# A change to a kernel

A Trainium2 kernel in raw Bass. Each change is traced through the code before it is run; then its result is given, and at the end why.

## The inputs

From the reference program:

~~~python
D_MODEL = 1024
BATCH = 1
SEQ = 512
DEPTH = 1
DEC_BATCH = 8
DEC_SEQ = 8
PAST_LEN = 1024
PAGE_SIZE = 128
N_HEADS = 16
N_KV_HEADS = 4
HEAD_DIM = D_MODEL // N_HEADS
GROUP = N_HEADS // N_KV_HEADS
WINDOW = 128
ATTN_BLOCK = WINDOW
D_ATTN = N_HEADS * HEAD_DIM
D_KV = N_KV_HEADS * HEAD_DIM
REC_HEADS = 8
REC_DK = 128
REC_DV = D_MODEL // REC_HEADS
D_REC_K = REC_HEADS * REC_DK
D_REC_V = REC_HEADS * REC_DV
REC_CHUNK = 64
D_FF = 4 * D_MODEL
N_MOD = 6
EPS = 1e-6
MASK_VALUE = -1e30
IN_SIZES = (D_ATTN, D_KV, D_KV, D_REC_K, D_REC_K, D_REC_V, D_REC_V, D_MODEL, D_MODEL)
IN_COLS = sum(IN_SIZES)
kernel_name = 'hybrid_swa_sink_alibi_hgrn2_adaln_step'
_drawn_inputs = setup_inputs
def setup_inputs(seed: int = 0) -> dict:
    key = jax.random.key(seed)
    ks = jax.random.split(key, 22)
    w_buf = min(WINDOW, PAST_LEN)
    def nrm(k, shape, scale):
        return jax.random.normal(k, shape, jnp.float32) * scale
    return {
        'x_prompt': nrm(ks[0], (BATCH, SEQ, D_MODEL), 1.0),
        'x_sample': nrm(ks[1], (DEC_BATCH, DEC_SEQ, D_MODEL), 1.0),
        'cache_win_k': nrm(ks[2], (DEPTH, DEC_BATCH, w_buf, N_KV_HEADS, HEAD_DIM), 1.0),
        'cache_win_v': nrm(ks[3], (DEPTH, DEC_BATCH, w_buf, N_KV_HEADS, HEAD_DIM), 1.0),
        'state_hgrn': nrm(ks[4], (DEPTH, DEC_BATCH, REC_HEADS, REC_DK, REC_DV), 0.3),
        'c_prompt': nrm(ks[5], (BATCH, D_MODEL), 1.0),
        'c_sample': nrm(ks[6], (DEC_BATCH, D_MODEL), 1.0),
        'norm_mix': 1.0 + nrm(ks[7], (DEPTH, D_MODEL), 0.02),
        'norm_mlp': 1.0 + nrm(ks[8], (DEPTH, D_MODEL), 0.02),
        'w_ada': nrm(ks[9], (DEPTH, D_MODEL, N_MOD * D_MODEL), 0.5 * D_MODEL ** -0.5),
        'b_ada': nrm(ks[10], (DEPTH, N_MOD * D_MODEL), 0.02),
        'w_in': nrm(ks[11], (DEPTH, D_MODEL, IN_COLS), D_MODEL ** -0.5),
        'attn_sinks': nrm(ks[12], (DEPTH, N_HEADS), 0.5),
        'hgrn_lb_logits': nrm(ks[13], (DEPTH, D_REC_K), 0.5),
        'hgrn_norm': 1.0 + nrm(ks[14], (DEPTH, D_REC_V), 0.02),
        'w_out': nrm(ks[15], (DEPTH, D_MODEL, D_MODEL), D_MODEL ** -0.5),
        'w_up': nrm(ks[16], (DEPTH, D_MODEL, D_FF), D_MODEL ** -0.5),
        'w_down': nrm(ks[17], (DEPTH, D_FF, D_MODEL), D_FF ** -0.5),
        'final_norm': 1.0 + nrm(ks[18], (D_MODEL,), 0.02),
    }
def setup_inputs(seed=0):
    import zlib
    import numpy as np
    out = dict(_drawn_inputs(seed))
    spreads = {}
    factors = {'state_hgrn': 8.0,
     'norm_mix': 2.82,
     'norm_mlp': 6.358,
     'attn_sinks': 29.853,
     'hgrn_norm': 8.0,
     'final_norm': 8.563}
    for name, (base, spread) in spreads.items():
        noise = np.random.default_rng([zlib.crc32(name.encode()), seed]).standard_normal(out[name].shape)
        drawn = base * np.exp(spread * noise) if base else spread * noise
        out[name] = __import__('jax').numpy.asarray(drawn.astype(out[name].dtype))
    for name, factor in factors.items():
        out[name] = (out[name] * factor).astype(out[name].dtype)
    return out
~~~

## The kernel

This version passes the check below. Parts that the changes do not touch are left out, as marked.

~~~python
import concourse.bass as bass
from concourse import mybir
from contextlib import ExitStack
F32 = mybir.dt.float32
F32R = mybir.dt.float32r
U8 = mybir.dt.uint8
ALU = mybir.AluOpType
ACT = mybir.ActivationFunctionType
AX = mybir.AxisListType
P = 128
DM = 1024
KT = DM // P
# ... lines 13 to 15 left out
TOK = SEQ + SMP
HALF = TOK // 2
# ... lines 18 to 24 left out
UC = 256
# ... lines 26 to 30 left out
MASK = (NL - 1) * HALF + TOK
# ... lines 32 to 40 left out
def units():
# ... lines 42 to 57 left out
    out += [("up", 0), ("up", 1)]
    for g in range(1, 8):
        out += [("up", 2 * g), ("up", 2 * g + 1), ("dn", 2 * g - 2), ("dn", 2 * g - 1)]
    return out + [("dn", 14), ("dn", 15)]
UNITS = units()
NTILES = dict(ada=1, v=5, ri=5, dn=4)
READER = dict(ada="dve", k="act", v="act", q="act", rf="act", ri="act", ga="act", gr="act", up="act",
              rq="tanh", rg="tanh", out="dve", dn="dve")
CHUNKS = dict(ada=1, v=2, ri=2, dn=2)
SUMMED = 4
CG = 32
FRONT = 8
ADA = [u for u, x in enumerate(UNITS) if x[0] == "ada"]
LATE = [u for u, x in enumerate(UNITS) if x[0] == "ada" and x[1] >= 20]
MID = [u for u in ADA if u >= FRONT and u not in LATE]
RING = [u for u in range(FRONT, len(UNITS)) if u not in ADA]
SLOT = {u: n % 2 for n, u in enumerate(RING)}
# ... lines 75 to 81 stand in the diff
WX = ["S3", "S2", "S4"]
TX = ["T2", "T1", "T3", "T4"]
class Tile:
    def __init__(self, t, u, kind, i, n, split, pair):
        self.t, self.u, self.kind, self.i, self.n, self.split, self.pair = t, u, kind, i, n, split, pair
        self.half = None
def halved(tiles_):
    out = tiles_[:-4]
    for x, h in [(x, h) for h in range(2) for x in tiles_[-4:]]:
        y = Tile(len(out), x.u, x.kind, x.i, x.n, x.split, (out[-1].pair + 1) % 2)
        y.half = h
        out.append(y)
    return out
def parts(x):
    if x.u in SEVEN:
        return 0 if x.n else len(PRODUCTS)
    return 1 if x.half is not None else CHUNKS.get(x.kind, 4)
def tiles():
    order, u = [], 0
    while u < len(UNITS):
        mine = [(u, n) for n in range(NTILES.get(UNITS[u][0], 2))]
# ... lines 103 to 107 left out
    out, splits, turn = [], [u for u, (kind, _) in enumerate(UNITS) if kind != "ada"], 0
    for u, n in order:
        kind, i = UNITS[u]
        split = None if kind == "ada" else splits.index(u)
        if u in MID:
            out.append(Tile(len(out), u, kind, i, n, split, (turn + 1) % 2))
        elif u < FRONT:
            out.append(Tile(len(out), u, kind, i, n, split, 4 + u % 4))
        elif kind == "v" and n < 2:
            out.append(Tile(len(out), u, kind, i, n, split, 2 + n))
        elif u in LATE:
            out.append(Tile(len(out), u, kind, i, n, split, 6 + i % 2))
        elif u in SEVEN:
            out.append(Tile(len(out), u, kind, i, n, split, 8 + n))
        else:
            out.append(Tile(len(out), u, kind, i, n, split, turn % 2))
            turn += 1
    return halved(out)
TILES = tiles()
SPLITS = [u for u, (kind, _) in enumerate(UNITS) if kind != "ada"]
CUTS = [len(PIECES) if u in SEVEN else 4 for u in SPLITS]
LAST = {u: max(x.t for x in TILES if x.u == u) for u in range(len(UNITS))}
FINAL = [x for x in TILES if x.kind == "dn" and x.i >= 14]
FINAL_K = [4 * (x.i - 14) + x.n for x in FINAL]
FINAL_COLS = {None: slice(0, TOK), 0: slice(0, 2 * P), 1: slice(2 * P, TOK)}
COPIES = [sum(2 - (x.half == 0) for x in FINAL[:j]) for j in range(len(FINAL) + 1)]
# ... lines 134 to 139 stand in the diff
def count_read(t, reader):
    if reader == "tanh":
        return TANH.index(t) + 1
    return sum(READER[x.kind] == reader for x in TILES[:t + 1])
PREP = 4
ORDER = [(hp, n) for hp in range(4) for n in range(TT)] + [(None, b) for b in range(NB)] + [(hp, n) for hp in range(4, 8) for n in range(TT)]
STEPS = PREP + len(ORDER)
AW = 2 * P + 2
def prep_slots():
    for s in range(PREP):
        yield [("a_score", s), ("a_max", s)]
def attention_slots():
    for s in range(PREP, STEPS + 3):
        ev = []
        if PREP + 1 <= s < STEPS + 1:
            ev += [("a_scale", s - 1)]
        if s < STEPS:
            ev += [("a_score", s), ("a_max", s)]
# ... lines 158 to 179 left out
def walk():
    first = {}
    for x in TILES:
        first.setdefault((x.kind, x.i), x.t)
    def spread(slots, begin, end):
        slots, chunks = list(slots), [(x.t, c) for x in TILES[begin:end] if x.u not in MID for c in range(parts(x))]
        for n, ev in enumerate(slots):
# ... lines 187 to 192 left out
        return x.kind in ("q", "rq") and first["q", 1] <= x.t < first["ga", 0]
    yield ("front",)
    k_tile = TILES[first["k", 0]]
    late = [x for x in TILES if x.u in LATE]
# ... lines 197 to 202 left out
    pairs = [TILES[p:p + 2] for p in range(0, FRONT, 2)]
# ... lines 204 to 211 left out
    yield ("load", AFTER[SPLITS[0]])
# ... lines 213 to 233 left out
    for x in TILES[FRONT:]:
# ... lines 235 to 242 left out
        if x.kind == "up" and x.i == 0 and x.n == 0:
            yield ("hi", x.split + 1)
            yield ("lo", x.split + 1, 0)
            yield ("finish_stats", 1)
            yield from product(late[0])
            yield from product(late[1])
            yield ("modulate", 1, 0)
            yield from sums(late[0])
            yield ("modulate", 1, 2)
            yield from sums(late[1])
        for c in range(parts(x)):
            if x is not k_tile or c == 3:
                yield ("mm", x, c)
            at_ = x.n * parts(x) + c
            if squared is not None and at_ == 0:
                yield ("low", squared, 0)
            elif squared is not None and at_ == 2:
# ... lines 260 to 264 left out
            if guest and c == 2:
                yield ("ada_sum", guest)
                yield ("evac", guest)
                if guest.u != MID[-1]:
                    yield ("load_mid", MID[MID.index(guest.u) + 1])
            if x.kind == "up" and x.i == 0 and x.n == 0 and c < 3:
                if c:
                    yield from sums(late[c + 1])
                if c < 2:
                    yield from product(late[c + 2])
                    yield ("modulate", 1, 2 * c + 4)
# ... lines 276 to 285 stand in the diff
                yield ("relu", squared)
            elif squared is not None and at_ == 1:
                yield ("squared", squared)
            if merging and c in (0, 2):
                yield ("merge", merging, c // 2)
                merging = None if c else merging
            at = x.n * parts(x) + c if x.half != 1 else 4
            if (x.kind, x.i) != ("up", 0) and x.split + 1 < len(SPLITS) and at < CUTS[x.split + 1]:
                if at == 0:
                    yield ("hi", x.split + 1)
                yield ("lo", x.split + 1, at)
                if at == CUTS[x.split + 1] - 1 and SPLITS[x.split + 1] in AFTER:
                    yield ("load", AFTER[SPLITS[x.split + 1]])
# ... lines 299 to 307 left out
        if x.u in SEVEN:
# ... lines 309 to 327 left out
        if x.kind == "rg":
            merging = x
            if x.t == LAST[x.u] and x.i == 3:
# ... lines 331 to 339 left out
        if x in FINAL:
            turning = FINAL.index(x)
# ... lines 342 to 348 left out
def program(nc, a, o):
# ... lines 350 to 352 left out
    with ctx:
# ... lines 354 to 365 left out
        part = [sb(f"part{i}", [P, UC]) for i in range(2)]
# ... lines 367 to 376 left out
        rb = sb("rb", [P, TOK])
        tmp = [sb(f"tmp{i}", [P, TOK]) for i in range(4)]
# ... lines 379 to 383 left out
        def stage(*tensors):
            st, out = ExitStack(), []
            for name, shape, *dt in tensors:
                out.append(sb(name, shape, *(dt or [F32]), st))
            st.close()
            return out
        ZS = [2 * TOK, 2 * TOK, 2 * TOK, 5 * UC]
        (xn, cn, cgate, vrow, *ada) = stage(
            ("xn", [P, TT + 1, DM]), ("cn", [NSEQ, DM]), ("cgate", [NSEQ, DM]), ("vrow", [NVEC, P]),
            *[(f"ada{i}", [P, UW]) for i in range(FRONT)])
        (xhat0,) = stage(("xhat0", [P, KT, TOK]))
        (Kc, levels_f, _, KcT, Qblk, _, Vc, biasP, dist, pr0, pr1, probsT, qT, kT, V, biasS, mid) = stage(
            ("Kc", [P, NB, KV * HD]), ("levels_f", [P, MASK]),
            ("gap0", [P, sum(ZS) - NB * KV * HD - MASK]),
            ("KcT", [P, NB, 2, P]), ("Qblk", [P, 2, NB, P]), ("gap1", [P, sum(ZS) - 4 * NB * P]),
            ("Vc", [P, NB, KV * HD]), ("biasP", [P, 2, AW]), ("dist", [P, 2, 2 * P]),
            ("pr0", [P, 2, AW]), ("pr1", [P, 2, AW]), ("probsT", [P, 512]),
            ("qT", [P, KT, TOK]), ("kT", [P, 4, TOK]), ("V", [P, TT + 1, KV * HD]), ("biasS", [P, P + 2 + 120]),
            ("mid", [P, UW]))
        probs = [pr0[:], pr1[:], rb[:, 0:2 * AW].rearrange("p (e c) -> p e c", e=2)]
        g_names = []
        for s in range(2):
            g_names += [(f"l{s}", [P, 2, TOK]), (f"kr{s}", [P, 2, TOK]), (f"qs{s}", [P, 2, TOK]), (f"rv{s}", [P, TT + 1, UC])]
        (l0, kr0, qs0, rv0, l1, kr1, qs1, rv1, orec, D, eD, qe0, qe1, ke0, ke1, att0, att1, osc, g0, g1, khT, S, S0, S1, vblk, qs_) = stage(
            *g_names, ("orec", [P, KT, TOK]), ("D", [P, TOK + QUADS]), ("eD", [P, TOK + QUADS]),
            ("qe0", [P, TOK + CG // 2]), ("qe1", [P, TOK + CG // 2]), ("ke0", [P, TOK + SMP]), ("ke1", [P, TOK + SMP]),
            ("att0", [P, TOK]), ("att1", [P, TOK]), ("osc", [P, TOK]), ("g0", [P, DECAY[P] + TT]), ("g1", [P, DECAY[P] + TT]),
            ("khT", [P, TT + 1, P]), ("S", [P, TT, P]), ("S0", [P, NB, P]), ("S1", [P, NB, P]), ("vblk", [SMP, NB // 2, P]), ("qs_", [P, 2, P]))
# ... lines 412 to 425 stand in the diff
        PS = ctx.enter_context(nc.psum_tensor("PS", [P, 8, 512], F32))
        A = [PS[:, 4 + i, :] for i in range(4)]
        s_const = sem("s_const")
        s_x = sem("s_x")
        s_cache, s_tables = sem("s_cache"), sem("s_tables")
        s_raw = [sem(f"s_raw{i}") for i in range(2)]
        s_spill = sem("s_spill")
        s_back = sem("s_back")
        s_s0 = sem("s_s0")
        s_state_out = sem("s_state_out")
        s_win = sem("s_win")
# ... lines 437 to 465 left out
        s_sq2, s_ahi, s_alo = sem("s_sq2"), sem("s_ahi"), sem("s_alo")
        s_tx, s_thi, s_tlo = sem("s_tx"), sem("s_thi"), sem("s_tlo")
        s_sum, s_prod, s_kept, s_freed, s_added, s_rhi, s_rlo = (sem(n) for n in ("s_sum", "s_prod", "s_kept", "s_freed", "s_added", "s_rhi", "s_rlo"))
# ... lines 469 to 474 left out
            def done(ins, s=None, by=1):
                s = own if s is None else s
                seen[s] = seen.get(s, 0) + by
                ins.then_inc(s, by)
                eng.wait_ge(s, seen[s])
            return done
        def pair_of(x):
            return PS[:, 2 * x.pair:2 * x.pair + 2, 0:HALF]
        def square(k):
            return tmp[k % 4] if k else rb
# ... lines 485 to 496 left out
        def weights(x, part, k, c0, cols=P):
            w = wR[split_index(x.split)]
            width = 512 if x.kind == "dn" else UC
            return w[:, part, k * width + c0:k * width + c0 + cols]
        def blocks(t, m, w):
            return t[:, 0:w].rearrange("p (a m) -> p a m", m=m)
        def decay(r, m, w):
            return G[r % 2][:, DECAY[m]:DECAY[m] + w // m].rearrange("p (a two) -> p a two", two=2)
        def cut(t, b):
            k, m = 4 * (int(b[1]) - 1), P * (int(b[0]) - 1)
            return t.rearrange("p (k c) -> p k c", c=UC)[:, k:k + 4, m:m + P]
        def columns(t):
            return t[:, 0:4 * P].rearrange("p (k c) -> p k c", c=P)
        def summed(b):
            return tmp[2 if b == "S3" else 3]
        def piece(n, b):
# ... lines 513 to 531 stand in the diff
            n = 2 * x.i + x.n
            return (n // 4 % 2) * 4 + n % 4
        def raw_loads(u):
            return sum(16 for v in RING if v <= u and SLOT[v] == SLOT[u])
        def sample(s):
            hp, b = ORDER[s - PREP]
            return b if hp is None else None
        def prompt_step(s):
            hp, n = ORDER[s - PREP]
            return hp, n, hp // 2, (0, 1) if n else (1,)
        block = ctx.enter_context(nc.Block())
        @block.sync
        def _(sp):
# ... lines 545 to 547 left out
            def load(u):
                kind, i = UNITS[u]
                if u in BEFORE:
                    sp.wait_ge(s_lo, cuts(SPLITS.index(BEFORE[u]) + 1))
                s = s_raw[SLOT[u]]
                dst = raw[SLOT[u]][:].rearrange("p (k c) -> p k c", c=UC)
                if kind == "dn":
                    g, half = divmod(i, 2)
                    src = a["w_down"][0][g * 512:(g + 1) * 512, half * 512:(half + 1) * 512]
                    dst = raw[SLOT[u]][:].rearrange("p (k c) -> p k c", c=512)
                elif kind == "out":
                    src = a["w_out"][0][:, i * UC:(i + 1) * UC]
                elif kind == "up":
# ... lines 561 to 564 left out
                sp.dma_start(dst, src.rearrange("(k p) c -> p k c", p=P)).then_inc(s, 16)
            def front_loads():
# ... lines 567 to 569 left out
                for u in range(FRONT):
                    at = UNITS[u][1] * UC
# ... lines 572 to 576 left out
            def load_mid(u):
                n = MID.index(u)
                sp.wait_ge(s_mm, LAST[MID[n - 1]] + 1 if n else FRONT)
                at = UNITS[u][1] * UC
# ... lines 581 to 596 left out
            for ev, *x in walk():
# ... lines 598 to 617 left out
                elif ev == "g_start":
                    r = x[0]
                    if r == 0:
                        sp.wait_ge(s_win, (2 + 2 * NB) * 16)
                        sp.wait_ge(s_otc, STEPS - PREP)
                        sp.wait_ge(s_mm, LAST[MID[-1]] + 1)
# ... lines 624 to 634 left out
                elif ev == "evac" and x[0].kind == "rg" and x[0].t == LAST[x[0].u] and x[0].i == 3:
# ... lines 636 to 640 left out
                    for i, u in enumerate(LATE):
                        at = UNITS[u][1] * UC
                        sp.dma_start(late[i][:].rearrange("p (k c) -> p k c", c=UC),
# ... lines 644 to 656 left out
        def _(pe):
# ... lines 658 to 678 left out
            def stats(n, half=None):
                if n == 2:
                    pe.wait_ge(s_acc, 2 * SUMMED + ADDED.index((half, SUMMED)) + 1)
# ... lines 682 to 684 left out
                    for k, src in [(0, rb)] + [(k, square(k)) for k in range(SUMMED + 1, KT)]:
                        if k:
                            j = max(j for j, x in enumerate(FINAL) if (x.half, FINAL_K[j]) == (half, k))
# ... lines 688 to 695 left out
                for k, src in [(0, rb)] + [(k, square(k)) for k in range(SUMMED + 1, KT)]:
                    if k:
                        pe.wait_ge(s_sq, n * KT + k + 1)
                    for h in range(2):
                        mm = pe.matmul(PS[:, stats_bank(n) + h, 0:HALF], ones[:], src[:, h * HALF:(h + 1) * HALF], start=(k == 0), stop=(k == KT - 1))
                mm.then_inc(s_stat, 1)
            def product(x, c):
                j = SEVEN.index(x.u)
                wa, tb, i, start = PRODUCTS[c]
                bank = bank_of(x, i)
                pe.wait_ge(s_lo, cuts(x.split, PIECES.index(wa) + 1))
                if j == 0 and c == 0:
                    pe.wait_ge(s_dve_free, count_read(LAST[LATE[-1]], "dve"))
# ... lines 709 to 716 stand in the diff
                elif c == 3:
                    if j:
                        pe.wait_ge(s_added, 3 * j)
                else:
# ... lines 721 to 727 stand in the diff
                    if tb in TX:
                        t = [tR[:, TX.index(tb), part, k * HALF:(k + 1) * HALF] for part in range(2)]
                    else:
                        kk, h = 4 * (int(tb[0]) - 1), int(tb[1]) - 1
                        t = [hR[:, part, (kk + k) * TOK + h * HALF:(kk + k) * TOK + (h + 1) * HALF] for part in range(2)]
                    for n, (l, r) in enumerate(((0, 0), (0, 1), (1, 0))):
                        mm = pe.matmul(bank[:, 0:HALF], w[l], t[r], start=(start and k == 0 and n == 0), stop=(k == 3 and n == 2), skip_group_check=True)
                if c == len(PRODUCTS) - 1:
                    mm.then_inc(s_mm, 2)
                else:
                    mm.then_inc(s_prod, 1)
            def tile_part(x, c):
                if x.u in SEVEN:
# ... lines 741 to 743 left out
                if c == 0:
                    y = FREED[x.t]
                    if y is not None:
                        reader = READER[y.kind]
                        pe.wait_ge(dict(act=s_act_free, dve=s_dve_free, tanh=s_tused)[reader], count_read(y.t, reader))
                    if x.kind == "ada" and x.u < FRONT:
                        pe.wait_ge(s_ada[x.u], 16)
                    elif x.u in LATE:
                        pe.wait_ge(s_late[LATE.index(x.u)], 16)
                    elif x.kind == "ada":
                        pe.wait_ge(s_mid, 16 * (MID.index(x.u) + 1))
                    elif x.n == 0:
                        pe.wait_ge(s_lo, cuts(x.split + 1))
                if x.kind == "ada":
                    w = ada[x.u] if x.u < FRONT else late[LATE.index(x.u)] if x.u in LATE else mid
# ... lines 759 to 763 left out
                if x.kind in ("v", "ri"):
                    for k in range(4 * c, 4 * c + 4):
                        lhs = [hR[:, part, k * TOK + x.n * P:k * TOK + (x.n + 1) * P] for part in range(2)]
                        for n, (l, w) in enumerate(((0, 0), (0, 1), (1, 0))):
# ... lines 768 to 772 left out
                if (x.kind, x.i) in JOINT:
# ... lines 774 to 776 left out
                    if c == 0 and y is not None:
                        pe.wait_ge(dict(act=s_act_free, dve=s_dve_free, tanh=s_tused)[READER[y.kind]], count_read(y.t, READER[y.kind]))
                    for k in (2 * c, 2 * c + 1):
                        pe.wait_ge(s_hlo, (KT if x.kind == "up" else 0) + k + 1)
                        for m in range(2):
                            for h in range(2):
                                for n, (w, r) in enumerate(((0, 0), (0, 1), (1, 0))):
                                    rhs = hR[:, r, k * TOK + h * HALF:k * TOK + (h + 1) * HALF]
                                    mm = pe.matmul(PS[:, 2 * ((x.pair + m) % 2) + h, 0:HALF], weights(x, w, k, m * P), rhs,
                                                   start=(k == 0 and n == 0), stop=(k == KT - 1 and n == 2))
                    if c == 3:
                        mm.then_inc(s_mm, 2)
                    return
                if x.half is not None:
                    h, ks, col = x.half, range(4), x.n * P
                elif x.kind == "dn":
                    h, ks, col = c, range(4), x.n * P
                else:
                    h, ks, col = c // 2, range(4 * (c % 2), 4 * (c % 2) + 4), x.n * P
                last = KT - 1 if x.kind != "dn" else 3
                for k in ks:
# ... lines 798 to 807 stand in the diff
                        if x.i == 0 and x.n == 0 and h == 0:
                            pe.wait_ge(s_mix, 2 * k + 2)
                        rhs = [actR[:, k, part, h * HALF:(h + 1) * HALF] for part in range(2)]
                    else:
                        rhs = [hR[:, part, k * TOK + h * HALF:k * TOK + (h + 1) * HALF] for part in range(2)]
                    for n, (w, r) in enumerate(((0, 0), (0, 1), (1, 0))):
                        size = HALF if x.half is None else FINAL_COLS[h].stop - FINAL_COLS[h].start
                        mm = pe.matmul(PS[:, 2 * x.pair + h, 0:size], weights(x, w, k, col), rhs[r],
                                       start=(k == 0 and n == 0), stop=(k == last and n == 2))
                if c == parts(x) - 1:
                    mm.then_inc(s_mm, 1)
            def ada_sum(x):
                n = ADA.index(x.u)
                pe.wait_ge(s_part, n + 1)
                for m in range(2):
                    mm = pe.matmul(ada_banks(x)[1][:, m * NSEQ:(m + 1) * NSEQ], part[n % 2][:, m * P:(m + 1) * P], collect[:], start=True, stop=True)
                mm.then_inc(s_asum, 1)
            def a_score(s):
                if s >= 1:
                    pe.wait_ge(s_max, s)
                if s < PREP:
                    if s == 0:
                        pe.wait_ge(s_cache, 2 * 16)
                        pe.wait_ge(s_dve_free, FRONT)
                        pe.wait_ge(s_act_free, count_read(LAST[UNITS.index(("v", 0))], "act"))
# ... lines 833 to 848 left out
                if hp % 2 == 0 and n == 0:
                    pe.wait_ge(s_act_free, count_read(LAST[UNITS.index(("q", hp // 2))], "act"))
# ... lines 851 to 897 left out
            def g_level(r, l):
# ... lines 899 to 916 left out
                if m < NT:
                    mm = pe.matmul(blocks(bank[:, SEQ // 2:HALF], m, SMP // 2), k[:, SEQ:TOK + SMP],
# ... lines 919 to 965 left out
            def g_norm(r):
                pe.wait_ge(s_osq, r + 1)
                for h in range(2):
                    mm = pe.matmul(A[2 + h][:, 0:HALF], ones[:], ATT[r % 2][:, h * HALF:(h + 1) * HALF], start=True, stop=True)
                mm.then_inc(s_ost, 1)
            def y_turn(j):
# ... lines 972 to 975 left out
                for n, i in enumerate(range(TT) if half is None else (2 * half, 2 * half + 1)):
# ... lines 977 to 1014 left out
        def _(act):
# ... lines 1016 to 1018 left out
                if not seen["logs"]:
                    act.preload_act_table_set("natural_log_exp_and_others")
                seen["logs"] = True
            def hi(n, q):
                u = SPLITS[n]
                if q == 0:
                    act.wait_ge(s_raw[SLOT[u]], raw_loads(u))
                    if n >= 2:
                        act.wait_ge(s_mm, LAST[SPLITS[n - 2]] + 1)
                if u in SEVEN:
                    b = PIECES[q]
# ... lines 1030 to 1036 stand in the diff
                cols = slice(q * UW // 4, (q + 1) * UW // 4)
                done(act.activation(wR[split_index(n)][:, 0, cols], raw[SLOT[u]][:, cols], ACT.Copy), s_hi)
            def halve(c):
                act.wait_ge(s_tx, c + 1)
                done(act.activation(tR[:, c, 0, :], tF[:, c, 1, :], ACT.Copy), s_thi)
            def seven(x, c):
                j = SEVEN.index(x.u)
                if c == 1:
                    return
                if c == 5:
                    act.wait_ge(s_added, 3 * j + 3)
                    done(act.activation(kept(x, 0)[:], kept(x, 0)[:], ACT.Relu))
                    squares_of(x, 0)
                    return
                if c == 6:
# ... lines 1052 to 1063 stand in the diff
                j = SEVEN.index(x.u)
                act.wait_ge(s_mm, x.t + 1)
                act.wait_ge(s_added, 3 * j + 2)
                done(act.activation(halves_of(x, 1)[0], bank_of(x, 0)[:, 0:HALF], ACT.Relu), s_freed)
                done(act.activation(halves_of(x, 1)[1], halves_of(x, 1)[1], ACT.Relu))
            def squares_of(x, n):
                i = 2 * x.i + n
                if i >= 8:
                    act.wait_ge(s_mm, LAST[UNITS.index(("dn", 2 * (i // 4 - 2) + 1))] + 1)
                t = kept(x, n)[:]
                done(act.activation(t, t, ACT.Square))
                done(act.activation(actR[:, i // 4 % 2 * 4 + i % 4, 0, :], t, ACT.Copy), s_rhi)
# ... lines 1076 to 1091 left out
            def last_squares(j):
# ... lines 1093 to 1096 left out
                if k > SUMMED:
                    act.wait_ge(s_acc, 2 * SUMMED + ADDED.index((None, k - 4)) + 1)
                if x.half != 0:
                    act.wait_ge(s_x2, KT + sum(y.half != 0 for y in FINAL[:j + 1]))
# ... lines 1101 to 1104 left out
            def rms(bank, size, signal):
                for h in range(2):
                    done(act.activation(rb[:, h * HALF:(h + 1) * HALF], PS[:, bank + h, 0:HALF], ACT.Ln, scale=1.0 / size, bias=eps[:, 0:1]))
                done(act.activation(rb[:], rb[:], ACT.Exp, scale=-0.5), signal)
# ... lines 1109 to 1124 left out
            def modulate(n, k0):
                sh, sc = (0, KT) if n == 0 else (3 * KT, 4 * KT)
                for k in (k0, k0 + 1):
# ... lines 1128 to 1131 left out
                    h = xhat1[:, k, :] if n else tmp[k % 4]
# ... lines 1133 to 1135 left out
            def evac(x):
                if READER[x.kind] == "dve":
# ... lines 1138 to 1140 left out
                if x.kind == "k":
                    done(act.activation(halves(kT[HD:P, 2 + x.n, :]), PS[0:HD, 2 * x.pair:2 * x.pair + 2, 0:HALF], ACT.Copy))
                    done(act.activation(halves(kT[0:HD, 2 + x.n, :]), PS[HD:P, 2 * x.pair:2 * x.pair + 2, 0:HALF], ACT.Copy))
# ... lines 1144 to 1146 left out
                elif x.kind in ("v", "ri"):
                    rows = P if x.n < TT else SMP
                    dst = V if x.kind == "v" else RV[x.i % 2]
                    done(act.activation(dst[0:rows, x.n, :], PS[0:rows, 2 * x.pair, 0:UC], ACT.Copy), s_act_free)
                elif x.kind == "rf":
# ... lines 1152 to 1155 left out
                        act.wait_ge(s_kr, n - 1)
                    done(act.activation(halves(tmp[x.n][:]), src, ACT.Sigmoid), s_act_free)
                    seen["logs"] = False
                    if x.n == 1:
                        logs_and_exps()
                elif x.kind in ("rq", "ga", "gr", "rg"):
                    n = seen["tanh"]
                    seen["tanh"] += 1
                    if n >= 2:
                        act.wait_ge(s_tused, n - 1)
                    s = s_act_free if x.kind in ("ga", "gr") else s_tanh
# ... lines 1167 to 1176 stand in the diff
                r = 2 * i + e
                logs_and_exps()
                if r >= 4:
                    act.wait_ge(s_D, r - 3)
                done(act.activation(L[i % 2][:, e, :], tmp[e][:], ACT.Ln, scale=omlb[:, r:r + 1], bias=lbe[:, r:r + 1]), s_ln)
            def a_exp(s):
                act.wait_ge(s_max, s + 1)
                m, p = small[:, s % 4], probs[s % 3]
                first, heads = (P - SMP, 1) if sample(s) is not None else (prompt_step(s)[3][0] * P, 2)
                for e in range(heads):
                    t = p[:, e, first:2 * P + 1]
# ... lines 1188 to 1228 left out
            def final(half):
                act.wait_ge(s_yc, COPIES[1 + max(j for j, x in enumerate(FINAL) if x.half == half)])
                for i in (2 * half + 1,):
                    done(act.activation(ysb[:, i, :], ysb[:, i, :], ACT.Copy, scale=rbt[:, i:i + 1]), s_y[i])
            for ev, *x in walk():
# ... lines 1234 to 1265 left out
                elif ev == "halve":
                    halve(*x)
# ... lines 1268 to 1276 left out
        def _(dve):
# ... lines 1278 to 1283 left out
            def front():
# ... lines 1285 to 1296 left out
                done(dve.tensor_tensor(lb[:], lo, lo, ALU.subtract), s_dve_front)
# ... lines 1298 to 1305 left out
                done(dve.tensor_tensor(lb[:], omlb[:], omlb[:], ALU.subtract))
# ... lines 1307 to 1315 left out
            def ada_part(x):
                n = ADA.index(x.u)
# ... lines 1318 to 1320 left out
                done(dve.tensor_copy(part[n % 2][:], ada_banks(x)[0]), s_part)
# ... lines 1322 to 1325 left out
            def modulate(n, k0):
                sh, sc = (0, KT) if n == 0 else (3 * KT, 4 * KT)
                def normalise(k):
                    if k < KT:
                        done(dve.tensor_tensor(xhat[n][:, k, :], xT[:, k, :], rb[:], ALU.mult), s_xr)
                if n == 0:
                    scale_vectors(0, k0)
                if k0 == 0:
                    dve.wait_ge(s_rb, n + 1)
                    if n:
                        dve.wait_ge(s_state_out, 32 * RH)
                        dve.wait_ge(s_mm, max(x.t for x in TILES if x.kind == "rg") + 1)
                    normalise(0)
                for k in (k0, k0 + 1):
                    if k >= 4 and n == 0:
                        dve.wait_ge(s_hlo, n * KT + k - 3)
                    hs = per_seq(xhat1[:, k, SEQ:TOK] if n else tmp[k % 4][:, SEQ:TOK])
# ... lines 1343 to 1345 left out
            def hi(n):
                u = SPLITS[n]
                dve.wait_ge(s_raw[SLOT[u]], raw_loads(u))
                done(dve.tensor_copy(wR[split_index(n)][:, 0, :], raw[SLOT[u]][:]), s_hi, 4)
            def lo(n, q):
                w = wR[split_index(n)]
                if n == 0:
                    done(dve.tensor_tensor(w[:, 1, :], raw[SLOT[SPLITS[n]]][:], w[:, 0, :].bitcast(F32), ALU.subtract), s_lo, 4)
                    return
                if SPLITS[n] in SEVEN:
                    sums(n, q)
                dve.wait_ge(s_hi, cuts(n, q + 1))
                if SPLITS[n] in SEVEN:
                    src, dst = piece(n, PIECES[q])
                    done(dve.tensor_tensor(dst[1], src, dst[0].bitcast(F32), ALU.subtract), s_lo)
                    return
                cols = slice(q * UW // 4, (q + 1) * UW // 4)
                done(dve.tensor_tensor(w[:, 1, cols], raw[SLOT[SPLITS[n]]][:, cols], w[:, 0, cols].bitcast(F32), ALU.subtract), s_lo)
            def combine():
                dve.wait_ge(s_hhi, 2 * KT)
                done(dve.tensor_tensor(combined("T1"), tokens_of("12"), tokens_of("11"), ALU.subtract))
                done(dve.tensor_tensor(combined("T2"), tokens_of("22"), combined("T1"), ALU.subtract))
                done(dve.tensor_tensor(combined("T4"), tokens_of("21"), combined("T2"), ALU.subtract), s_tx, 2)
                done(dve.tensor_tensor(combined("T3"), tokens_of("22"), tokens_of("12"), ALU.subtract), s_tx, 2)
            def halve(c):
                dve.wait_ge(s_thi, c + 1)
                done(dve.tensor_tensor(tR[:, c, 1, :], tF[:, c, 1, :], tR[:, c, 0, :].bitcast(F32), ALU.subtract), s_tlo)
            def sums(n, q):
                u = SPLITS[n]
                w = raw[SLOT[u]][:]
                one, three = columns(summed("S1")), columns(summed("S3"))
                if q == 0:
                    dve.wait_ge(s_raw[SLOT[u]], raw_loads(u))
                    done(dve.tensor_tensor(one, cut(w, "21"), cut(w, "22"), ALU.add), s_sum)
                    done(dve.tensor_tensor(three, cut(w, "11"), cut(w, "21"), ALU.subtract), s_sum)
                elif q == 3:
                    done(dve.tensor_tensor(one, one, cut(w, "11"), ALU.subtract), s_sum)
                elif q == 5:
                    done(dve.tensor_tensor(one, cut(w, "12"), one, ALU.subtract), s_sum)
            def seven(x, c):
                j = SEVEN.index(x.u)
                if c == 1:
                    to, add, copies = halves_of(x, 0)[0], bank_of(x, 1)[:, 0:HALF], 1
                elif c == 5:
# ... lines 1390 to 1392 left out
                    to, add, copies = halves_of(x, 0)[1], bank_of(x, 2)[:, 0:HALF], 2
# ... lines 1394 to 1398 left out
            def low(x, n):
                i = 2 * x.i + n
                dve.wait_ge(s_rhi, 2 * SEVEN.index(x.u) + n + 1)
                a_ = actR[:, i // 4 % 2 * 4 + i % 4]
                done(dve.tensor_tensor(a_[:, 1, :], kept(x, n)[:], a_[:, 0, :].bitcast(F32), ALU.subtract), s_rlo)
# ... lines 1404 to 1411 left out
            def residual(x, m, gate):
                b0_ = 2 * x.pair
                dve.wait_ge(s_mm, x.t + 1)
                cut = SEQ - HALF
                done(dve.scalar_tensor_tensor(xT[:, m, 0:HALF], PS[:, b0_, 0:HALF], mods[:, gate + m, 0:1], xT[:, m, 0:HALF], ALU.mult, ALU.add))
                done(dve.scalar_tensor_tensor(xT[:, m, HALF:SEQ], PS[:, b0_ + 1, 0:cut], mods[:, gate + m, 0:1], xT[:, m, HALF:SEQ], ALU.mult, ALU.add))
                done(dve.tensor_tensor(per_seq(tmp_s[:]), per_seq(PS[:, b0_ + 1, cut:HALF]), mod_s(gate + m), ALU.mult), s_dve_free)
# ... lines 1419 to 1421 left out
            def evac(x):
                if x.kind == "ada":
                    m = 2 * x.i
                    dve.wait_ge(s_asum, ADA.index(x.u) + 1)
                    done(dve.tensor_tensor(mods[:, m:m + 2, :], ada_banks(x)[1].rearrange("p (m c) -> p m c", c=NSEQ),
                                           vec[:, VN["bada"] + m:VN["bada"] + m + 2].unsqueeze(2).to_broadcast([P, 2, NSEQ]), ALU.add), s_dve_free)
                elif x.kind == "rf":
                    n, e = 2 * x.i + x.n, x.n
                    t = tmp[e]
                    dve.wait_ge(s_act_free, count_read(x.t, "act"))
                    done(dve.tensor_scalar(KR[x.i % 2][:, e, :], t[:], 1.0, nomlb[:, n:n + 1], ALU.subtract, ALU.mult), s_kr)
                elif x.kind in ("rq", "ga", "gr", "rg"):
                    n = seen["tanh"]
                    seen["tanh"] += 1
                    t = tmp[2 + n % 2]
                    if x.kind in ("ga", "gr"):
                        dve.wait_ge(s_act_free, count_read(x.t, "act"))
                    else:
                        dve.wait_ge(s_tanh, sum(TILES[y].kind in ("rq", "rg") for y in TANH[:n + 1]))
                    r = 2 * x.i + x.n
                    if x.kind == "rq":
                        done(dve.scalar_tensor_tensor(halves(QS[x.i % 2][:, x.n, :]), halves(t[:]), 1.0, pair_of(x), ALU.add, ALU.mult), s_tused)
                    elif x.kind == "ga":
                        dve.wait_ge(s_otc, STEPS - PREP)
                        done(dve.scalar_tensor_tensor(attnT[:, r, :], t[:], 1.0, attnT[:, r, :], ALU.add, ALU.mult), s_tused)
                    elif x.kind == "gr":
                        done(dve.scalar_tensor_tensor(orec[:, r, :], t[:], 1.0, orec[:, r, :], ALU.add, ALU.mult), s_tused)
                    else:
                        done(dve.scalar_tensor_tensor(halves(tmp[x.n][:]), halves(t[:]), 1.0, pair_of(x), ALU.add, ALU.mult), s_tused)
                elif x.kind == "up":
                    n = 2 * x.i + x.n
                    if n == 0:
# ... lines 1454 to 1461 stand in the diff
                    residual(x, 2 * x.i + x.n, 2 * KT)
                elif x.half is not None:
                    last_residual(x, FINAL_K[FINAL.index(x)], 5 * KT)
                elif x.kind == "dn":
                    residual(x, 4 * (x.i % 2) + x.n, 5 * KT)
            def q_blocks(i):
                if i == 0:
                    done(dve.memset(Qblk[:].rearrange("p a b c -> p (a b c)"), 0.0))
                    done(dve.memset(V[SMP:P, TT, :], 0.0))
                dve.wait_ge(s_act_free, count_read(LAST[UNITS.index(("q", i))], "act"))
# ... lines 1472 to 1518 left out
            def merge(x, step):
                m, r = tmp[x.n], 2 * x.i + x.n
# ... lines 1521 to 1523 left out
                else:
                    done(dve.tensor_scalar(actR[:, r, 0, :], m[:], 0.5, None, ALU.mult), s_mix)
                    done(dve.scalar_tensor_tensor(actR[:, r, 1, :], m[:], 0.5, actR[:, r, 0, :].bitcast(F32), ALU.mult, ALU.subtract), s_mix)
            def g_diff(r):
# ... lines 1528 to 1536 left out
                done(dve.tensor_tensor(d[:, :, 0], d[:, :, 1], l[:, :, 1], ALU.subtract))
                done(dve.tensor_tensor(d[:, :, 3], d[:, :, 2], l[:, :, 3], ALU.add))
                done(dve.tensor_tensor(D[:, TOK:], l[:, :, 0], d[:, :, 0], ALU.subtract), s_D)
# ... lines 1540 to 1564 left out
            def g_level(r, l):
# ... lines 1566 to 1576 left out
                at = TOK + (l - 1) * HALF
                done(dve.copy_predicated(blocks(att, 2 * m, w)[:, :, m:2 * m], blocks(levels[:, at:at + HALF], m, w // 2), blocks(A[l % 2], m, w // 2)), s_pred)
# ... lines 1579 to 1603 left out
            def g_scale(r):
                dve.wait_ge(s_rbo, r + 1)
                done(dve.scalar_tensor_tensor(orec[:, r, :], osc[:], vec[:, VN["hgrn"] + r:VN["hgrn"] + r + 1], rb[:], ALU.mult, ALU.mult), s_or)
# ... lines 1607 to 1619 left out
            for ev, *x in walk():
# ... lines 1621 to 1649 left out
                elif ev == "halve":
                    halve(*x)
# ... lines 1652 to 1674 left out
        def _(pool):
            done = ordered(pool, s_pool)
            def squares(n, k):
                if 0 < k <= SUMMED:
                    pool.wait_ge(s_sq, n * KT + k + 1)
                    done(pool.tensor_tensor(rb[:], rb[:], square(k)[:], ALU.add), s_acc)
            def last_squares(j):
                x, k = FINAL[j], FINAL_K[j]
                cols = FINAL_COLS[x.half]
                if 0 < k <= SUMMED:
                    pool.wait_ge(s_sq, 2 * KT + j + 1)
                    done(pool.tensor_tensor(rb[:, cols], rb[:, cols], square(k)[:, cols], ALU.add), s_acc)
            def modulate(n, k0):
                for k in (k0, k0 + 1):
                    pool.wait_ge(s_hhi, n * KT + k + 1)
                    cols = slice(k * TOK, (k + 1) * TOK)
                    h = xhat1[:, k, :] if n else tmp[k % 4][:]
# ... lines 1692 to 1701 stand in the diff
                        squares(0, k)
                elif ev == "stats":
                    squares(*x)
                elif ev == "last_squares":
                    last_squares(*x)
                elif ev == "modulate":
                    modulate(*x)
                elif ev == "evac":
                    evac(*x)
def constants():
    import numpy as np
# ... lines 1713 to 1723 left out
    lv = np.zeros((P, NL - 1, HALF), np.float32)
    s = np.arange(P)
    for l, m in enumerate(LEVELS[1:]):
        tt = np.arange(TOK if m < NT else SEQ).reshape(-1, 2 * m)[:, m:].ravel()
        for c, t_ in enumerate(tt):
# ... lines 1729 to 1765 left out
~~~

## The check

Each version is built for the chip and then run in the instruction-level simulator with its race detector on. The run must end, and the outputs must be finite and agree with the reference within bounds. A version can fail by a data race, a semaphore race, a deadlock, NaN or inf, wrong values, a read of memory that it has not written, or a refusal by the build. The simulator fills memory that was never written with NaN and refuses most reads of bytes that still belong to an earlier tile.

## Change 1, to the kernel above

~~~diff
--- before.py
+++ after.py
@@ -75,7 +75,7 @@
 BEFORE = {u: RING[n - 2] for n, u in enumerate(RING) if n >= 2}
 AFTER = {u: RING[n + 2] for n, u in enumerate(RING) if n + 2 < len(RING)}
 JOINT = (("k", 0), ("up", 0))
-SEVEN = [u for u, x in enumerate(UNITS) if x[0] == "up" and x[1] >= 2]
+SEVEN = [u for u, x in enumerate(UNITS) if x[0] == "up" and x[1] >= 3 and x[1] % 2]
 PRODUCTS = [("11", "11", 0, True), ("12", "21", 1, True), ("S2", "T2", 0, False), ("S1", "T1", 2, True),
             ("S3", "T3", 0, False), ("S4", "22", 2, False), ("22", "T4", 0, False)]
 PIECES = ["11", "12", "S1", "S3", "S2", "22", "S4"]
@@ -134,6 +134,7 @@
 ADDED = [(x.half, k) for x, k in zip(FINAL, FINAL_K) if 0 < k <= SUMMED]
 def cuts(n, q=0):
     return sum(CUTS[:n]) + q
+PLAIN = [x.t for x in TILES if x.kind == "up" and x.u not in SEVEN]
 TANH = [x.t for x in TILES if x.kind in ("rq", "ga", "gr", "rg")]
 FREED = {x.t: max((y for y in TILES[:x.t] if y.pair == x.pair), key=lambda y: y.t, default=None) for x in TILES}
 GUEST = {x.t + 1: x for x in TILES if x.u in MID}
@@ -276,10 +277,10 @@
                 yield ("lo", x.split + 1, c + 1)
                 if c == 2:
                     yield ("load", AFTER[SPLITS[x.split + 1]])
-            if x.kind == "up" and x.i == 0 and x.n == 0 and c == 3:
+            if x.kind == "up" and x.i == 1 and at_ == 0:
                 yield ("combine",)
-            if x.kind == "up" and x.i == 1 and x.n == 0:
-                yield ("halve", c)
+            if x.kind == "up" and x.i == 1 and 2 <= at_ < 6:
+                yield ("halve", at_ - 2)
             if x.u in SEVEN:
                 yield ("seven", x, c)
             if squared is not None and at_ == 0:
@@ -412,14 +413,11 @@
         L, KR, QS, RV = [l0, l1], [kr0, kr1], [qs0, qs1], [rv0, rv1]
         QE, KE, ATT, G = [qe0, qe1], [ke0, ke1], [att0, att1], [g0, g1]
         (_, levels) = stage(("gap4", [P, 24600]), ("levels", [P, MASK], U8))
-        (actR, tR, *wx0, xhat1) = stage(("actR", [P, KT, 2, TOK], F32R), ("tR", [P, 4, 2, 4 * HALF], F32R),
-                                        *[(f"wx0_{b}", [P, 2, 4 * P], F32R) for b in WX[:2]], ("xhat1", [P, KT, TOK]))
-        (_, _, _, *wx1, kept1) = stage(("gap5", [P, KT * 2 * TOK]), ("gap6", [P, 4 * 2 * 4 * HALF]), ("gap8", [P, 2 * 2 * 4 * P]),
-                                       *[(f"wx1_{b}", [P, 2, 4 * P], F32R) for b in WX + ["late"]], ("kept1", [P, TOK]))
-        KEPT = [tmp[0:2], [rb, kept1]]
+        (actR, tR, xhat1) = stage(("actR", [P, KT, 2, TOK], F32R), ("tR", [P, 4, 2, 4 * HALF], F32R), ("xhat1", [P, KT, TOK]))
+        (_, _, *wX, kept0, kept1) = stage(("gap5", [P, KT * 2 * TOK]), ("gap6", [P, 4 * 2 * 4 * HALF]),
+                                          *[(f"wx_{b}", [P, 2, 4 * P], F32R) for b in WX], ("kept0", [P, TOK]), ("kept1", [P, TOK]))
         (_, tF) = stage(("gap7", [P, KT * 2 * TOK]), ("tF", [P, 4, 2, 4 * HALF]))
         (_, *late) = stage(("gap3", [P, KT * 2 * TOK]), *[(f"late{i}", [P, UW]) for i in range(len(LATE))])
-        wX = {SPLITS.index(SEVEN[0]) % 2: [*wx0, wx1[3]], SPLITS.index(SEVEN[1]) % 2: wx1[0:3]}
         xhat = [xhat0, xhat1]
         (_, ysb) = stage(("gap2", [P, KT * 2 * TOK]), ("ysb", [P, TT + 1, DM]))
         xw = xhat1
@@ -513,19 +511,19 @@
             u = SPLITS[n]
             w = wR[split_index(n)]
             if b in WX:
-                dst = [columns(wX[n % 2][WX.index(b)][:, part, :]) for part in range(2)]
+                dst = [columns(wX[WX.index(b)][:, part, :]) for part in range(2)]
             else:
                 dst = [cut(w[:, part, :], "21" if b == "S1" else b) for part in range(2)]
             return (columns(summed(b)) if b[0] == "S" else cut(raw[SLOT[u]][:], b)), dst
         def bank_of(x, i):
-            return A[(0 if x.i % 2 == 0 else 3) if i == 0 else i]
+            return A[(3, 1, 2)[i]]
         def tokens_of(b):
             k, h = 4 * (int(b[0]) - 1), int(b[1]) - 1
             return xhat1[:, k:k + 4, h * HALF:(h + 1) * HALF]
         def combined(b):
             return tF[:, TX.index(b), 1, :].rearrange("p (k c) -> p k c", c=HALF)
         def kept(x, n):
-            return KEPT[x.i % 2][n]
+            return (kept0, kept1)[n]
         def halves_of(x, n):
             return kept(x, n)[:, 0:HALF], kept(x, n)[:, HALF:TOK]
         def act_tile(x):
@@ -709,8 +707,8 @@
                 if j == 0 and tb in TX:
                     pe.wait_ge(s_tlo, TX.index(tb) + 1)
                 if c == 0:
-                    if j >= 2:
-                        pe.wait_ge(s_freed, j - 1)
+                    if j:
+                        pe.wait_ge(s_freed, j)
                 elif c == 1:
                     if j:
                         pe.wait_ge(s_added, 3 * j - 2)
@@ -721,7 +719,7 @@
                     pe.wait_ge(s_kept, 4 * j + {2: 1, 4: 2, 5: 3, 6: 4}[c])
                 for k in range(4):
                     if wa in WX:
-                        w = [wX[x.split % 2][WX.index(wa)][:, part, k * P:(k + 1) * P] for part in range(2)]
+                        w = [wX[WX.index(wa)][:, part, k * P:(k + 1) * P] for part in range(2)]
                     else:
                         m, kk = {"11": (0, 0), "12": (0, 4), "S1": (1, 0), "22": (1, 4)}[wa]
                         w = [weights(x, part, kk + k, m * P) for part in range(2)]
@@ -798,10 +796,11 @@
                     if x.kind == "dn":
                         slot_ = (x.i // 2 % 2) * 4 + k
                         if x.n == 0 and h == 0 and x.i % 2 == 0:
-                            if 4 * (x.i // 2) + k < 2 * UNITS[SEVEN[0]][1]:
-                                pe.wait_ge(s_alo, k + 1)
+                            of = UNITS.index(("up", 2 * (x.i // 2) + k // 2))
+                            if of in SEVEN:
+                                pe.wait_ge(s_rlo, 2 * SEVEN.index(of) + k % 2 + 1)
                             else:
-                                pe.wait_ge(s_rlo, 4 * (x.i // 2) + k + 1 - 2 * UNITS[SEVEN[0]][1])
+                                pe.wait_ge(s_alo, PLAIN.index(LAST[of] - 1 + k % 2) + 1)
                         tokens = slice(h * HALF, (h + 1) * HALF) if x.half is None else FINAL_COLS[x.half]
                         rhs = [actR[:, slot_, part, tokens] for part in range(2)]
                     elif x.kind == "out":
@@ -1030,7 +1029,7 @@
                     src, dst = piece(n, b)
                     if b[0] == "S":
                         act.wait_ge(s_sum, 4 * SEVEN.index(u) + ["S1", "S3", "S2", "S4"].index(b) + 1)
-                    if u == SEVEN[1] and b in WX or u == SEVEN[0] and b == "S4":
+                    if u == SEVEN[0] and b in WX:
                         act.wait_ge(s_tx, 4)
                     done(act.activation(dst[0], src, ACT.Copy), s_hi)
                     return
@@ -1052,12 +1051,10 @@
                     return
                 bank = bank_of(x, PRODUCTS[c][2])
                 act.wait_ge(s_prod, 6 * j + c + 1)
-                if j == 0:
-                    act.wait_ge(s_alo, 2 * x.i)
-                elif j >= 2 and c == 0:
-                    act.wait_ge(s_rlo, 2 * j - 3)
-                elif j >= 2 and c == 3:
-                    act.wait_ge(s_rlo, 2 * j - 2)
+                if j and c == 0:
+                    act.wait_ge(s_rlo, 2 * j - 1)
+                elif j and c == 3:
+                    act.wait_ge(s_rlo, 2 * j)
                 dst = {0: (0, 0), 2: (0, 1), 3: (1, 0), 4: (1, 1)}[c]
                 done(act.activation(halves_of(x, dst[0])[dst[1]], bank[:, 0:HALF], ACT.Copy), s_kept)
             def relu(x):
@@ -1167,10 +1164,10 @@
                     done(act.activation(halves(tmp[2 + n % 2][:]), src, ACT.Tanh, scale=0.5), s)
                     seen["logs"] = False
                 elif x.kind == "up":
-                    n = 2 * x.i + x.n
+                    n = PLAIN.index(x.t)
                     if n >= 2:
                         act.wait_ge(s_alo, n - 1)
-                    t = tmp[n % 2][:]
+                    t = tmp[x.n][:]
                     done(act.activation(halves(t), src, ACT.Relu), s_act_free)
                     done(act.activation(t, t, ACT.Square), s_sq2)
             def log_gate(i, e):
@@ -1454,8 +1451,8 @@
                         dve.wait_ge(s_mm, max(y.t for y in TILES if y.kind == "out") + 1)
                     if n >= 8:
                         dve.wait_ge(s_mm, LAST[UNITS.index(("dn", 2 * (n // 4 - 2) + 1))] + 1)
-                    dve.wait_ge(s_sq2, n + 1)
-                    done(dve.tensor_copy(actR[:, act_tile(x), 0, :], tmp[n % 2][:]), s_ahi)
+                    dve.wait_ge(s_sq2, PLAIN.index(x.t) + 1)
+                    done(dve.tensor_copy(actR[:, act_tile(x), 0, :], tmp[x.n][:]), s_ahi)
                 elif x.kind == "out":
                     if x.i == 0 and x.n == 0:
                         dve.wait_ge(s_back, 16)
@@ -1692,10 +1689,9 @@
                     done(pool.tensor_tensor(hR[:, 1, cols], h, hR[:, 0, cols].bitcast(F32), ALU.subtract), s_hlo)
             def evac(x):
                 if x.kind == "up":
-                    n = 2 * x.i + x.n
-                    pool.wait_ge(s_ahi, n + 1)
+                    pool.wait_ge(s_ahi, PLAIN.index(x.t) + 1)
                     a_ = actR[:, act_tile(x)]
-                    done(pool.tensor_tensor(a_[:, 1, :], tmp[n % 2][:], a_[:, 0, :].bitcast(F32), ALU.subtract), s_alo)
+                    done(pool.tensor_tensor(a_[:, 1, :], tmp[x.n][:], a_[:, 0, :].bitcast(F32), ALU.subtract), s_alo)
             for ev, *x in walk():
                 if ev == "norm":
                     for k in range(KT):
~~~

### Trace

1. The hunks, in order.
- `SEVEN`: from every `up` with index at least 2 (14 units) to `up` 3, 5, ..., 15 (7 units). `up` 2, 4, ..., 14 become plain, which alters `parts`, `CUTS`, pairs and evacuation.
- `PLAIN`: a new list of the tile numbers of plain `up` tiles.
- `walk`: `combine` moves to `up` 1 at `at_ == 0`, and `halve` to `at_` 2..5.
- Staging: one `wX` set and `kept0`, `kept1` laid over `xhat1`, which moves down.
- `piece`, `bank_of`, `kept`: single sets; banks A[3], A[1], A[2].
- PE: the `s_freed` wait, the `wX` index, and `dn` waits on `s_alo`/`s_rlo`.
- ACT: the `s_tx` wait, the `s_rlo` waits, the `s_alo` index by `PLAIN`, and `tmp` by `x.n`.
- DVE and Pool: `s_sq2` and `s_ahi` indices by `PLAIN`.

2. Staging. TOK = 576 and HALF = 288. In floats, `actR` takes 9216 and `tR` 9216, so `xhat1` now starts at 18432 and ends at 23040 (before: 20480 to 25088). `wX` is three times 1024, to 21504; `kept0` ends at 22080 and `kept1` at 22656. All lie inside `xhat1`, so space does not grow. Could ACT overwrite `xhat1` before its readers finish? The first writes are S pieces of `up` 3, and `if u == SEVEN[0] and b in WX: act.wait_ge(s_tx, 4)` orders them after `combine`. Pool's reads signal `s_hlo`. `up` 0 on PE waits for every `s_hlo` of its eight k, and `hi` of `up` 3 waits for `s_mm` of `up` 1. Both readers are covered.

3. `xhat1` at its lower address also lies over `att0`, `att1`, `osc`, `g0`, `g1` and the head of `khT`. ATT is read by `g_norm`, whose result reaches DVE through `dve.wait_ge(s_rbo, r + 1)` in `g_scale`, which reads `osc` itself; `normalise` comes later on that DVE. What `xw` is used for is in lines left out. No fault is shown.

4. `combine` and `halve`. `tF` lies over `late`. The late sums end during `up` 0, and `combine` now comes later, in `up` 1. `s_tx` becomes 2 after T4 and 4 after T3. `halve(c)` waits for c+1, at most 4, and S pieces come during `up` 2, after `combine` in every walk. There is no cycle here.

5. Reuse of `wX`. `up` 5's `hi` waits for `s_mm` of the split two earlier, `dn` 1, which PE issues after `up` 3. The skill page on TensorE says matmuls complete in program order, so `up` 3's reads of `wX` are over. The single set suffices.

6. Reuse of `kept`. ACT at c == 0 waits `s_rlo` at 2j-1 and at c == 3 for 2j. For j = 1 these are 1 and 2, the two `low` results of `up` 3, made during the `dn` tiles that follow it. The index is right.

7. Bank A[3] serves product 0 of every seven. `pe.wait_ge(s_freed, j)` for j = 1 needs one `relu`, which increments `s_freed` once, in the tile after `up` 3. Last j = 6 needs 6. Fine. A[1] and A[2] keep their `s_added` waits.

8. `dn` waits. `dn` 2 has k = 0, 1 from `up` 4's predecessor group: `of` = `up` 2, `s_alo` 5 and 6; k = 2, 3 from `up` 3, `s_rlo` 1 and 2. `dn` 14 takes `up` 14 and `up` 15: `s_alo` 17 and 18 of 18, and `s_rlo` 13 and 14 of 14. This assumes the two tiles of an `up` are adjacent in `TILES`. The counts agree.

9. `tmp[0]`, `tmp[1]`: plain tile n in `PLAIN` waits `s_alo` at n-1, the low of tile n-2, which used the same `tmp[x.n]`. `summed` uses `tmp[2]` and `tmp[3]`. No conflict.

10. Now plain `up` tiles follow a seven. Their PSUM pairs are `turn % 2`, banks 0 to 3, shared with `dn`; sevens take pairs 8 and 9 and do not advance `turn`. `FREED` gives the previous tile of the same pair, and PE waits `count_read(y.t, reader)` with `READER` "act" for `up`. Does that count match what ACT increments? `count_read` is `sum(READER[x.kind] == reader for x in TILES[:t + 1])`, which counts every tile of kind `up`, sevens included, and two tiles per seven.

11. Increments of `s_act_free` for `up`: the plain branch of ACT's `evac` does `done(act.activation(halves(t), src, ACT.Relu), s_act_free)`, one per plain tile. The seven path increments `s_kept`, `s_freed` (`relu`) and `s_rhi` (`squares_of`). A seven cannot take the plain branch, since `PLAIN.index(x.t)` would not find it. The printed seven lines increment `s_act_free` nowhere; lines 1076 to 1091 and 309 to 327 are left out.

12. Let K be the act tiles before `up` 0. `up` 0, 1, 2 bring K+6.
- `dn` 0 n = 0 shares its pair with `up` 2 n = 0: PE waits K+5, and ACT reaches K+6. Passes. `dn` 0 n = 1 waits K+6, passes.
- `up` 4 n = 0 and n = 1 follow `dn` 1 tiles, whose reader is "dve". Passes. ACT then reaches K+8.
- `dn` 2 n = 0 shares its pair with `up` 4 n = 0. `count_read` gives K + 6 + 2 (the two `up` 3 tiles) + 1 = K+9. ACT holds at K+8.

13. Can K+9 still arrive? The next increment is the evacuation of `up` 6 n = 0, which needs `s_mm` from PE matmuls that stand after `dn` 2 on PE's queue (`UNITS` gives up 4, up 5, dn 2, dn 3, up 6). PE stands at the wait, so ACT never gets there. In the old version every seven came after the last plain `up`, so no "act" count ever spanned a seven; the old constant therefore does not excuse this one.

14. Weighing. Buffers, banks and the re-indexed semaphores close. The riskiest of them, `wX` over `xhat1`, is closed by the `s_tx` wait. The one fault is PE's wait of K+9 against K+8 at `dn` 2. It does not depend on schedule, and only an unseen increment of `s_act_free` by the seven path could lift it. The forecast is a hang at `dn` 2, with no earlier failure found.

Verdict before the run: it deadlocks (chance of passing: 10 in 100).

### Result

The version deadlocked.

~~~text
DeadlockException: Deadlock detected!
simulate(): machine quiescent with 14 timeline(s) still parked — deadlock:
  Core 0: PE waits for ACT, ACT waits for PE.
  Core 0: PE is stuck at I-6351 (EventSemaphore, just before kernel.py:814): s_act_free (Sem113) is 67 and must be >= 68. ACT I-10662 (Activation, kernel.py:1171) would add 1, but comes 12 instructions after I-10640, where ACT is stuck; 9 more instructions would add to it.
  Core 0: ACT is stuck at I-10640 (Activation, kernel.py:1037): s_mm (Sem112) is 127 and must be >= 131. PE I-6378 (Ma
~~~

## Trying a fix

Steps 10 to 13 found this fault: at `dn` 2, PE needs `s_act_free` 68 (K+9) and holds 67 (K+8), and ACT's later increments come behind its wait for `s_mm`. `count_read` must leave tiles of `SEVEN` out; that mends every caller.

~~~diff
--- before.py
+++ after.py
@@ -142,5 +142,5 @@
     if reader == "tanh":
         return TANH.index(t) + 1
-    return sum(READER[x.kind] == reader for x in TILES[:t + 1])
+    return sum(READER[x.kind] == reader and x.u not in SEVEN for x in TILES[:t + 1])
 PREP = 4
 ORDER = [(hp, n) for hp in range(4) for n in range(TT)] + [(None, b) for b in range(NB)] + [(hp, n) for hp in range(4, 8) for n in range(TT)]
~~~

At `dn` 2 the count becomes K+7, the evacuation of `up` 4 n = 0, so PE waits for exactly the read that frees its pair, and later sevens no longer shift the count. Counts before `up` 3 and all "dve" counts stay. No memory changes. The remaining risk is a fault behind `dn` 2, in the left-out tail or in `xw` over `wX` and `kept`; the printed waits there close, so passing is likely. Chance of passing: 85 in 100.

The patched version passed the check.

The run confirms that the changed count ends the deadlock, and the check found no further fault behind `dn` 2; the patched version was not run on a chip. The patch cures the fault. PE now waits for exactly the evacuation that frees its pair, and no part of the change or overlap is given up. The open risk that the forecast named in `xw` over `wX` and `kept` did not show in the simulator.

## Why change 1 failed

PE's wait on `s_act_free` is meant to name the number of increments made up to the release it needs. A count by kind gives that number only while every tile of the counted kinds, up to the one that PE waits for, adds to the semaphore once. Before the change, no tile that adds to `s_act_free` came after a seven, so no "act" wait spanned one. On a chip the wait could not be met either: the Trainium skill's page on debugging hangs names unsatisfiable semaphore waits as a cause.

The trace in hindsight. The forecast before the first run was right, and steps 10 to 13 decided it; they hold.

Step 11 rested on left-out lines for the seven path; the value in the message settles that no seven had added to `s_act_free`. Step 3 left the use of `xw` open, and step 8 assumed adjacent `up` tiles; both stand unchanged in the patched version, so the simulator found no fault in them there.

To carry over. When a change moves some tiles of a kind to another signalling path and lets the remaining tiles come after them, recount each wait value that is summed by kind against the increments that each path makes.
